# Prompt attention: query-key matmuls issued two heads at a time, with a new PSUM bank layout and new waits for banks 4 to 7

A Trainium2 kernel in raw Bass, reviewed for correctness before it was run.

## The reference

~~~python
import math
import jax, jax.numpy as jnp
from jax import lax
import numpy as np
D_MODEL = 1024
BATCH = 1
SEQ = 1024
DEPTH = 1
DEC_BATCH = 8
DEC_SEQ = 1
PAST_LEN = 8192
PAGE_SIZE = 128
D_MIX = D_MODEL
N_HEADS_A = 8
HEAD_DIM_A = 64
N_KV_A = 2
N_HEADS_IDX = 8
HEAD_DIM_IDX = 64
TOPK_MAX = 256
Q_BLOCK = 128
N_HEADS_R = 8
DK_R = 64
DV_R = (D_MIX - N_HEADS_A * HEAD_DIM_A) // N_HEADS_R
HGRN_CHUNK = 64
D_FF = 2816
LN_EPS = 1e-5
RMS_EPS = 1e-6
DN_ALPHA = (2 * DEPTH) ** 0.25
DN_BETA = (8 * DEPTH) ** -0.25
A_Q = N_HEADS_A * HEAD_DIM_A
A_KV = N_KV_A * HEAD_DIM_A
I_Q = N_HEADS_IDX * HEAD_DIM_IDX
I_K = HEAD_DIM_IDX
I_W = N_HEADS_IDX
R_QF = N_HEADS_R * DK_R
R_V = N_HEADS_R * DV_R
SPLIT_SIZES = (A_Q, A_KV, A_KV, I_Q, I_K, I_W, R_QF, R_QF, R_V, R_V)
SPLIT_POINTS = tuple(int(s) for s in np.cumsum(SPLIT_SIZES)[:-1])
D_IN = int(sum(SPLIT_SIZES))
kernel_name = "hymba_dsa_hgrn2_macaron_deepnorm_step"
F32 = jnp.float32
def layer_norm(x, g, b):
    x32 = x.astype(F32)
    mu = jnp.mean(x32, -1, keepdims=True)
    xc = x32 - mu
    var = jnp.mean(xc * xc, -1, keepdims=True)
    return (xc * lax.rsqrt(var + LN_EPS) * g.astype(F32) + b.astype(F32)).astype(x.dtype)
def swiglu(x, wg, wu, wd):
    return (jax.nn.silu(x @ wg) * (x @ wu)) @ wd
def ffn_sublayer(x, wg, wu, wd, g, b):
    return layer_norm(DN_ALPHA * x + 0.5 * swiglu(x, wg, wu, wd), g, b)
def split_projection(h, w_in):
    return jnp.split(h @ w_in, SPLIT_POINTS, axis=-1)
def gather_rows(rows, idx):
    return jax.vmap(lambda a, i: a[i])(rows, idx)
def indexer_scores(qi, wi, kidx, valid):
    logits = jnp.einsum('bqhd,bld->bqhl', qi.astype(F32), kidx.astype(F32)) * (HEAD_DIM_IDX ** -0.5)
    score = jnp.einsum('bqh,bqhl->bql', wi.astype(F32) * (N_HEADS_IDX ** -0.5), jax.nn.relu(logits))
    return jnp.where(valid, score, -jnp.inf)
def sparse_attend(q, k_sel, v_sel, valid):
    B, Q, H, DH = q.shape
    G = k_sel.shape[3]
    qg = q.astype(F32).reshape(B, Q, G, H // G, DH)
    s = jnp.einsum('bqgrd,bqkgd->bqgrk', qg, k_sel.astype(F32)) * (DH ** -0.5)
    s = jnp.where(valid[:, :, None, None, :], s, -jnp.inf)
    p = jax.nn.softmax(s, axis=-1)
    o = jnp.einsum('bqgrk,bqkgd->bqgrd', p, v_sel.astype(F32))
    return o.reshape(B, Q, H * DH).astype(q.dtype)
def hgrn_lower_bound(lb_param, layer):
    return jnp.cumsum(jax.nn.softmax(lb_param.astype(F32), axis=0), axis=0)[layer]
def hgrn2_recurrence(q, k, v, logf, s0, chunk):
    B, T, H, DK = q.shape
    DV = v.shape[-1]
    n = T // chunk
    def to_chunks(a):
        return a.reshape(B, n, chunk, H, a.shape[-1]).transpose(1, 0, 3, 2, 4)
    tri = jnp.tril(jnp.ones((chunk, chunk), bool))[None, None, :, :, None]
    def step(S, inp):
        qc, kc, vc, gc = inp
        b = jnp.cumsum(gc, axis=2)
        diff = b[:, :, :, None, :] - b[:, :, None, :, :]
        decay = jnp.exp(jnp.where(tri, diff, -jnp.inf))
        A = jnp.einsum('bhtd,bhsd,bhtsd->bhts', qc, kc, decay)
        o = jnp.einsum('bhts,bhse->bhte', A, vc) + jnp.einsum('bhtd,bhde->bhte', qc * jnp.exp(b), S)
        b_last = b[:, :, -1:, :]
        S = jnp.exp(b_last[:, :, 0, :])[..., None] * S + jnp.einsum('bhsd,bhse->bhde', kc * jnp.exp(b_last - b), vc)
        return S, o
    S, o = lax.scan(step, s0, (to_chunks(q), to_chunks(k), to_chunks(v), to_chunks(logf)))
    o = o.transpose(1, 0, 3, 2, 4).reshape(B, T, H, DV)
    return o, S
def hgrn2_branch(rq, rf, ri, rg, lb, norm_g, s0, chunk):
    B, T, _ = rq.shape
    f = lb + (1.0 - lb) * jax.nn.sigmoid(rf.astype(F32))
    logf = jnp.log(f)
    kk = 1.0 - f
    shp = (B, T, N_HEADS_R, DK_R)
    o, s_new = hgrn2_recurrence(rq.astype(F32).reshape(shp), kk.reshape(shp),
                                ri.astype(F32).reshape(B, T, N_HEADS_R, DV_R),
                                logf.reshape(shp), s0.astype(F32), chunk)
    o = o * lax.rsqrt(jnp.mean(o * o, -1, keepdims=True) + RMS_EPS)
    o = o.reshape(B, T, R_V) * norm_g.astype(F32) * jax.nn.silu(rg.astype(F32))
    return o.astype(rq.dtype), s_new.astype(rq.dtype)
def mixer_prompt(h, w_in, w_out, lb, norm_g):
    B, S, _ = h.shape
    q, k, v, qi, ki, wi, rq, rf, ri, rg = split_projection(h, w_in)
    q = q.reshape(B, S, N_HEADS_A, HEAD_DIM_A)
    k = k.reshape(B, S, N_KV_A, HEAD_DIM_A)
    v = v.reshape(B, S, N_KV_A, HEAD_DIM_A)
    qi = qi.reshape(B, S, N_HEADS_IDX, HEAD_DIM_IDX)
    n_sel = min(TOPK_MAX, S // 4)
    qbs = min(Q_BLOCK, S)
    nb = S // qbs
    key_pos = jnp.arange(S)
    def blocks(a):
        return a.reshape((B, nb, qbs) + a.shape[2:]).swapaxes(0, 1)
    def attend_block(args):
        q_b, qi_b, w_b, start = args
        pos = start + jnp.arange(qbs)
        valid = key_pos[None, :] <= pos[:, None]
        score = indexer_scores(qi_b, w_b, ki, valid[None])
        _, idx = lax.top_k(score, n_sel)
        flat = idx.reshape(B, qbs * n_sel)
        k_sel = gather_rows(k, flat).reshape(B, qbs, n_sel, N_KV_A, HEAD_DIM_A)
        v_sel = gather_rows(v, flat).reshape(B, qbs, n_sel, N_KV_A, HEAD_DIM_A)
        return sparse_attend(q_b, k_sel, v_sel, idx <= pos[None, :, None])
    starts = jnp.arange(nb, dtype=jnp.int32) * qbs
    o_attn = lax.map(attend_block, (blocks(q), blocks(qi), blocks(wi), starts))
    o_attn = o_attn.swapaxes(0, 1).reshape(B, S, A_Q)
    s0 = jnp.zeros((B, N_HEADS_R, DK_R, DV_R), F32)
    o_r, s_new = hgrn2_branch(rq, rf, ri, rg, lb, norm_g, s0, min(HGRN_CHUNK, S))
    m = jnp.concatenate([o_attn, o_r], axis=-1) @ w_out
    return m, k, v, ki, s_new
def mixer_sample(h, cache_k, cache_v, cache_kidx, state, page_table, w_in, w_out, lb, norm_g):
    B, T, _ = h.shape
    q, k, v, qi, ki, wi, rq, rf, ri, rg = split_projection(h, w_in)
    q = q.reshape(B, T, N_HEADS_A, HEAD_DIM_A)
    k = k.reshape(B, T, N_KV_A, HEAD_DIM_A)
    v = v.reshape(B, T, N_KV_A, HEAD_DIM_A)
    qi = qi.reshape(B, T, N_HEADS_IDX, HEAD_DIM_IDX)
    n_pages = page_table.shape[1]
    past = n_pages * PAGE_SIZE
    L = past + T
    n_sel = min(TOPK_MAX, L // 4)
    ki_past = cache_kidx[page_table].reshape(B, past, HEAD_DIM_IDX).astype(ki.dtype)
    ki_all = jnp.concatenate([ki_past, ki], axis=1)
    pos = past + jnp.arange(T)
    valid = jnp.arange(L)[None, :] <= pos[:, None]
    score = indexer_scores(qi, wi, ki_all, valid[None])
    _, idx = lax.top_k(score, n_sel)
    in_past = (idx < past)[..., None, None]
    pidx = jnp.minimum(idx, past - 1)
    phys = page_table[jnp.arange(B)[:, None, None], pidx // PAGE_SIZE]
    off = pidx % PAGE_SIZE
    nidx = jnp.clip(idx - past, 0, T - 1).reshape(B, T * n_sel)
    k_new = gather_rows(k, nidx).reshape(B, T, n_sel, N_KV_A, HEAD_DIM_A)
    v_new = gather_rows(v, nidx).reshape(B, T, n_sel, N_KV_A, HEAD_DIM_A)
    k_sel = jnp.where(in_past, cache_k[phys, off].astype(k.dtype), k_new)
    v_sel = jnp.where(in_past, cache_v[phys, off].astype(v.dtype), v_new)
    o_attn = sparse_attend(q, k_sel, v_sel, idx <= pos[None, :, None])
    o_r, s_new = hgrn2_branch(rq, rf, ri, rg, lb, norm_g, state, T)
    m = jnp.concatenate([o_attn, o_r], axis=-1) @ w_out
    return m, k, v, ki, s_new
def setup_inputs(seed: int = 0) -> dict:
    key = jax.random.key(seed)
    ks = jax.random.split(key, 32)
    n_pages = PAST_LEN // PAGE_SIZE
    n_used = DEC_BATCH * n_pages
    n_phys = n_used + max(1, n_used // 4)
    def nrm(k, shape, scale=1.0):
        return jax.random.normal(k, shape, F32) * scale
    def gain(k, shape):
        return 1.0 + 0.02 * jax.random.normal(k, shape, F32)
    page_table = jax.random.permutation(ks[0], n_phys)[:n_used].reshape(DEC_BATCH, n_pages).astype(jnp.int32)
    return {
        "x_prompt": nrm(ks[1], (BATCH, SEQ, D_MODEL)),
        "x_sample": nrm(ks[2], (DEC_BATCH, DEC_SEQ, D_MODEL)),
        "cache_k": nrm(ks[3], (DEPTH, n_phys, PAGE_SIZE, N_KV_A, HEAD_DIM_A)),
        "cache_v": nrm(ks[4], (DEPTH, n_phys, PAGE_SIZE, N_KV_A, HEAD_DIM_A)),
        "cache_kidx": nrm(ks[5], (DEPTH, n_phys, PAGE_SIZE, HEAD_DIM_IDX)),
        "state_hgrn": nrm(ks[6], (DEPTH, DEC_BATCH, N_HEADS_R, DK_R, DV_R), 0.5),
        "page_table": page_table,
        "w_in": nrm(ks[7], (DEPTH, D_MODEL, D_IN), D_MODEL ** -0.5),
        "w_out": nrm(ks[8], (DEPTH, D_MIX, D_MODEL), DN_BETA * D_MIX ** -0.5),
        "hgrn_lb": nrm(ks[9], (DEPTH + 1, R_QF)),
        "hgrn_norm_g": gain(ks[10], (DEPTH, R_V)),
        "ffn1_wg": nrm(ks[11], (DEPTH, D_MODEL, D_FF), D_MODEL ** -0.5),
        "ffn1_wu": nrm(ks[12], (DEPTH, D_MODEL, D_FF), D_MODEL ** -0.5),
        "ffn1_wd": nrm(ks[13], (DEPTH, D_FF, D_MODEL), DN_BETA * D_FF ** -0.5),
        "ffn2_wg": nrm(ks[14], (DEPTH, D_MODEL, D_FF), D_MODEL ** -0.5),
        "ffn2_wu": nrm(ks[15], (DEPTH, D_MODEL, D_FF), D_MODEL ** -0.5),
        "ffn2_wd": nrm(ks[16], (DEPTH, D_FF, D_MODEL), DN_BETA * D_FF ** -0.5),
        "ln1_g": gain(ks[17], (DEPTH, D_MODEL)),
        "ln1_b": nrm(ks[18], (DEPTH, D_MODEL), 0.02),
        "ln2_g": gain(ks[19], (DEPTH, D_MODEL)),
        "ln2_b": nrm(ks[20], (DEPTH, D_MODEL), 0.02),
        "ln3_g": gain(ks[21], (DEPTH, D_MODEL)),
        "ln3_b": nrm(ks[22], (DEPTH, D_MODEL), 0.02),
    }
def reference(x_prompt, x_sample, cache_k, cache_v, cache_kidx, state_hgrn, page_table,
              w_in, w_out, hgrn_lb, hgrn_norm_g,
              ffn1_wg, ffn1_wu, ffn1_wd, ffn2_wg, ffn2_wu, ffn2_wd,
              ln1_g, ln1_b, ln2_g, ln2_b, ln3_g, ln3_b):
    yp, ys = x_prompt, x_sample
    kp_l, vp_l, kip_l, sp_l = [], [], [], []
    ks_l, vs_l, kis_l, ss_l = [], [], [], []
    for l in range(DEPTH):
        lb = hgrn_lower_bound(hgrn_lb, l)
        hp = ffn_sublayer(yp, ffn1_wg[l], ffn1_wu[l], ffn1_wd[l], ln1_g[l], ln1_b[l])
        hs = ffn_sublayer(ys, ffn1_wg[l], ffn1_wu[l], ffn1_wd[l], ln1_g[l], ln1_b[l])
        mp, kp, vp, kip, sp = mixer_prompt(hp, w_in[l], w_out[l], lb, hgrn_norm_g[l])
        ms, ksn, vsn, kisn, ssn = mixer_sample(hs, cache_k[l], cache_v[l], cache_kidx[l], state_hgrn[l],
                                            page_table, w_in[l], w_out[l], lb, hgrn_norm_g[l])
        hp = layer_norm(DN_ALPHA * hp + mp, ln2_g[l], ln2_b[l])
        hs = layer_norm(DN_ALPHA * hs + ms, ln2_g[l], ln2_b[l])
        yp = ffn_sublayer(hp, ffn2_wg[l], ffn2_wu[l], ffn2_wd[l], ln3_g[l], ln3_b[l])
        ys = ffn_sublayer(hs, ffn2_wg[l], ffn2_wu[l], ffn2_wd[l], ln3_g[l], ln3_b[l])
        kp_l.append(kp); vp_l.append(vp); kip_l.append(kip); sp_l.append(sp)
        ks_l.append(ksn); vs_l.append(vsn); kis_l.append(kisn); ss_l.append(ssn)
    k_prompt = jnp.stack(kp_l)
    v_prompt = jnp.stack(vp_l)
    kidx_prompt = jnp.stack(kip_l)
    state_prompt = jnp.stack(sp_l)
    k_sample = jnp.stack(ks_l)
    v_sample = jnp.stack(vs_l)
    kidx_sample = jnp.stack(kis_l)
    state_sample = jnp.stack(ss_l)
    return (yp, ys, k_prompt, v_prompt, kidx_prompt, state_prompt, k_sample, v_sample, kidx_sample, state_sample)
_drawn_inputs = setup_inputs
def setup_inputs(seed=0):
    import zlib
    import numpy as np
    out = dict(_drawn_inputs(seed))
    spreads = {}
    factors = {'hgrn_norm_g': 23.426,
     'ln2_g': 2.817,
     'ln2_b': 2.911,
     'ln3_g': 7.572,
     'ln3_b': 7.774,
     'cache_k': 3.427,
     'cache_v': 2.736,
     'cache_kidx': 2.822}
    for name, (base, spread) in spreads.items():
        noise = np.random.default_rng([zlib.crc32(name.encode()), seed]).standard_normal(out[name].shape)
        drawn = base * np.exp(spread * noise) if base else spread * noise
        out[name] = __import__('jax').numpy.asarray(drawn.astype(out[name].dtype))
    for name, factor in factors.items():
        out[name] = (out[name] * factor).astype(out[name].dtype)
    return out
~~~

## The kernel before

This version passed the check below.

Parts that the change does not touch are left out, as marked.

~~~python
import math
from contextlib import ExitStack
import numpy as np
import concourse.bass as bass
from concourse import mybir
def build_decoder_step(nc, I, O):
    f32, u32, i32 = mybir.dt.float32, mybir.dt.uint32, mybir.dt.int32
    ALU, ACT, AX = mybir.AluOpType, mybir.ActivationFunctionType, mybir.AxisListType
    P = 128
    D = 1024
    DT = D // P
    SEQ, NB = 1024, 8
    TOK = SEQ + NB
    TG = 3
    TW = TOK // TG
    BLK = SEQ // P
    FF = 2816
    FT = FF // P
    SLAB = 256
    NSLAB = FF // SLAB
    H, HD, GRP = 8, 64, 2
    TOPK = 256
    PAGE, NPAGES, NPHYS = 128, 64, 640
    FIRST_TOPK = TOPK // P
    QB0, KB0, QI0, KI0, RQ0, RF0, RI0, RG0 = 0, 512, 768, 1280, 1352, 1864, 2376, 2888
    ALPHA = 2.0 ** 0.25
    LN_EPS, RMS_EPS = 1e-5, 1e-6
    NEG = -3.0e38
    MASKED = 1.0e30
    KSCALE = HD ** -0.5
    ctx = ExitStack()
    with ctx:
        def sb(name, shape, dt=f32):
            return ctx.enter_context(nc.sbuf_tensor(name, shape, dt))
        def sem(name):
            return ctx.enter_context(nc.semaphore(name))
        def dram(name, shape):
            return nc.dram_tensor(name, shape, f32, kind="Internal").ap()
        ACTS = sb("acts", [P, DT, TOK])
        BIG = sb("big", [P, FT * TOK])
        RING = sb("weight_ring", [P, 4, DT * SLAB])
        WD = sb("down_weights", [P, 2, FT * P])
        TMP = sb("tmp", [P, 4 * TOK])
        AUX = sb("aux", [P, 2048])
        PS = ctx.enter_context(nc.psum_tensor("ps", [P, 8, 512], f32))
        IDENT = sb("ident", [P, P])
        MEAN1 = sb("mean_ones", [P, P])
        HALF1 = sb("half_ones", [P, P])
        TRI = sb("tri", [P, P])
        ROW63 = sb("row63", [P, 2, NB])
        CAUSAL = sb("causal", [P, 2 * P])
        LEVELS = sb("level_masks", [P, 7, P], mybir.dt.uint8)
        PARAMS = sb("params", [P, 6, DT])
        LB = sb("lower_bound", [P, 4, 4])
        BITS = sb("bits", [P, 33], u32)
        IOTA = sb("iota_slots", [P, TOPK])
        SLOT = sb("slot", [P, 2])
        CAND = sb("candidate", [P, 10], u32)
        FOUND = sb("found", [P, 10], u32)
        REJ = sb("rejected", [P, 10], u32)
        CNT = sb("counts", [P, 10])
        SMALL = sb("small", [P, 240])
        PGI = sb("page_ids", [P, 4], i32)
        PGX = sb("page_rows", [P, 8, 4], u32)
        GIDX = sb("gather_rows", [P, 16], u32)
        HT = BIG[:, :].rearrange("p (f t) -> p f t", t=TOK)
        XIN = BIG[:, 0:9 * D].rearrange("p (b d) -> p b d", d=D)
        C4 = 4 * TOK
        QIT = BIG[:, 0:C4].rearrange("p (f t) -> p f t", t=TOK)
        QT = BIG[:, C4:2 * C4].rearrange("p (f t) -> p f t", t=TOK)
        RI = BIG[:, 2 * C4:2 * C4 + 4096].rearrange("p (b c) -> p b c", c=512)
        OTA, OTR = QIT, BIG[:, 2 * C4:3 * C4].rearrange("p (f t) -> p f t", t=TOK)
        RG = BIG[:, 3 * C4:3 * C4 + 9 * 512].rearrange("p (b c) -> p b c", c=512)
# ... lines 74 to 76 left out
        KV = BIG[:, o_kv:o_kv + 9 * 256].rearrange("p (b c) -> p b c", c=256)
        assert o_kv + 9 * 256 <= FT * TOK
        SQ = BIG[:, 3 * C4:3 * C4 + 2 * DT * TW].rearrange("p (u d t) -> p u d t", u=2, d=DT)
        SG = TMP[:, 0:TOK].rearrange("p (g t) -> p g t", t=TW)
        SUM = TMP[:, TOK:2 * TOK].rearrange("p (g t) -> p g t", t=TW)
        VAR = TMP[:, 2 * TOK:3 * TOK].rearrange("p (g t) -> p g t", t=TW)
        RSTD = TMP[:, 3 * TOK:4 * TOK].rearrange("p (g t) -> p g t", t=TW)
        XOUT = BIG[:, 0:2 * D].rearrange("p (u d) -> p u d", d=D)
# ... lines 85 to 107 left out
        MIX = [[(w_in, QI0, 256)], [(w_in, QI0 + 256, 256)], [(w_in, KB0, 256)], [(w_in, KI0, 72)],
# ... lines 109 to 120 left out
        EPS = SMALL[:, 232:236]
        MIXER = True
        KX = QT_ = BIG[:, C4:C4 + 4096].rearrange("p (u c) -> p u c", c=1024)
        KD = BIG[:, 2 * C4 + 2304:2 * C4 + 3072].rearrange("p (u c) -> p u c", c=384)
        KXT = BIG[:, 2 * C4:2 * C4 + 2048].rearrange("p (u c) -> p u c", c=1024)
        DPROD = BIG[:, 2 * C4 + 2048:2 * C4 + 2304].rearrange("p (u c) -> p u c", c=P)
        RELU = BIG[:, 3 * C4:3 * C4 + 2048].rearrange("p (u c) -> p u c", c=1024)
        QITOK = BIG[0:NB, 3 * C4 + 2048:3 * C4 + 2560].rearrange("p (h d) -> p h d", d=HD)
        QIPROD = BIG[0:NB, 3 * C4 + 2560:3 * C4 + 3072].rearrange("p (h d) -> p h d", d=HD)
        SCORE_AT = {b: P * sum(range(FIRST_TOPK + 1, b + 1)) for b in range(FIRST_TOPK, BLK)}
        WDF = WD[:, :, :].rearrange("p s c -> p (s c)")
# ... lines 132 to 134 left out
        RIS = WDF[0:NB, o_wd:o_wd + 512]
        SDEC = WDF[:, o_wd + 512:o_wd + 512 + 516].rearrange("p (g k) -> p g k", k=PAGE + 1)
        SDECF = WDF[:, o_wd + 512:o_wd + 512 + 516]
        HD3 = WDF[:, o_wd + 1028:o_wd + 1124].rearrange("p (w t b) -> p w t b", w=3, t=4)
        QB = WDF[:, o_wd + 1124:o_wd + 1252].rearrange("p (r h b) -> p r h b", r=2, h=H)
        assert o_wd + 1252 <= 2 * FT * P
        KIW = AUX[:, 0:9 * 72].rearrange("p (b c) -> p b c", c=72)
        WIS = AUX[:, 648:648 + 72].rearrange("p (b h) -> p b h", h=H)
        JUNK = BIG[:, o_kv + 2304:o_kv + 2560].bitcast(mybir.dt.uint8)
        DCMP = K3[:, 2, 9 * HD:9 * HD + 258].bitcast(mybir.dt.bfloat16).rearrange("p (g k) -> p g k", k=PAGE + 1)
        DEQ, DRK = TMP[:, 1540:2056], TMP[:, 2056:2572]
        DGT = TMP[:, 1024:1540]
        RESET = TMP[:, 2572:3088]
        o_hot = 2 * TOK
        DONE_HOT = BIG[:, o_hot:o_hot + 1024].rearrange("p (g r) -> p g r", r=TOPK)
        DRANK = BIG[:, o_hot + 1024:o_hot + 1540].rearrange("p (g k) -> p g k", k=PAGE + 1)
        DJUNK = BIG[:, o_hot + 1540:o_hot + 1540 + P]
        EQ, PRE, GT = TMP[:, 1024:2048], TMP[:, 2048:3072], TMP[:, 3072:4096]
        HQ, HF, HK = (BIG[:, TOK * i:TOK * (i + 1)] for i in range(3))
        PF, SF = BIG[:, 3 * TOK:3 * TOK + SEQ], TMP[:, 0:1024]
        LV = TMP[:, 1024:3072].rearrange("p (u t) -> p u t", t=SEQ)
        KTOK = TMP[:, 3072:4096].rearrange("p (c x) -> p c x", x=P)
        AT = AUX[:, :].rearrange("p (u c t) -> p u c t", u=2, c=BLK)
        SC = K3[:, 2, 0:9 * HD].rearrange("p (c e) -> p c e", e=HD)
        OSQ = LV[:, 0, :]
        SM = TMP[:, 0:2048].rearrange("p (u c) -> p u c", c=1024)
        PT = TMP[:, 2048:4096].rearrange("p (u c) -> p u c", c=1024)
        OTOK = AUX[:, 0:1024].rearrange("p (u c) -> p u c", c=512)
        KS = BIG[:, 2 * C4:2 * C4 + 2048].rearrange("p (j c) -> p j c", c=P)
        VS = BIG[:, 2 * C4 + 2048:2 * C4 + 4096].rearrange("p (j c) -> p j c", c=P)
        KTD = TMP[:, 0:2056].rearrange("p (b c) -> p b c", c=TOPK + 1)
        SDD = TMP[0:H, 2056:4112].rearrange("p (b c) -> p b c", c=TOPK + 1)
        PTD = AUX[:, 0:P].rearrange("p (j h) -> p j h", h=H)
        PTN = AUX[0:1, P:P + 64].rearrange("p (b h) -> p b h", h=H)
        QD = AUX[:, 192:256].rearrange("p (h b) -> p h b", b=NB)
        OD = AUX[0:H, 1024:2048].rearrange("p (b c) -> p b c", c=P)
        VN = K3[0:1, 2, 0:1024].rearrange("p (b c) -> p b c", c=P)
        S0 = BIG[:, C4:C4 + 2048].rearrange("p (t b e) -> p t b e", t=4, b=NB)
        VB = BIG[:, C4 + 2048:C4 + 4096].rearrange("p (t b e) -> p t b e", t=4, b=NB)
# ... lines 174 to 178 left out
        NORMG = sb("norm_g", [P, 512])
        WDEC = SMALL[:, 0:32].rearrange("p (g h) -> p g h", h=H)
        DCNT, GTC, PCC = SMALL[:, 32:36], SMALL[:, 36:40], SMALL[:, 40:48]
        NEED, EXCL, INCL = SMALL[:, 48:52], SMALL[:, 52:56], SMALL[:, 56:60]
        KEY, PG = SMALL[:, 64:80], SMALL[:, 80:96]
        NMX, MX = SMALL[:, 96:98], SMALL[:, 98:100]
        SUMS = SMALL[:, 104:120].rearrange("p (u h) -> p u h", h=H)
        RSUM = SMALL[:, 120:128]
        SS, SR = SMALL[:, 128:144], SMALL[:, 144:160]
        CGP, NEEDP = SMALL[:, 160:166], SMALL[:, 166:172]
        DL, SN = SMALL[0:NB, 172:180], SMALL[0:NB, 180:181]
        NF, DMX, DSUM = SMALL[0:H, 184:192], SMALL[0:H, 192:200], SMALL[0:H, 200:208]
        NFW = SMALL[0:H, 208:216]
        DSS = SMALL[0:NB, 216:224]
# ... lines 193 to 226 left out
        UNITS = [("f", "qi", 0 + j // 2, j % 2, tg, j) for j in range(4) for tg in range(TG)]
# ... lines 228 to 231 left out
        NRI = len(UNITS)
# ... lines 233 to 236 left out
        NBITS = 32
        EARLY = 4
        LOOPED = NBITS - 3 * EARLY
        def steps():
            return [(b, h) for b in range(BLK - 1, -1, -1) for h in range(H)]
        STEPS = steps()
        NPASS = 8
# ... lines 244 to 246 left out
        def pool_consts(pool, G, link):
# ... lines 248 to 269 left out
            G.memset(BITS[:, 32:33], 0).then_inc(maps_built, 1)
            with nc.allow_non_contiguous_dma(reason="page ids and bounds, one element per partition"):
                pool.dma_start(PGI[:, :], I["page_table"].rearrange("(g h) n -> (h n) g", h=2)).then_inc(pages_in, 16)
                for r in range(2):
                    pool.dma_start(LB[:, r, :], I["hgrn_lb"][r].rearrange("(t p) -> p t", p=P)).then_inc(lb_in, 16)
                pool.dma_start(NORMG[:, :], I["hgrn_norm_g"][0:1, :].to_broadcast([P, 512])).then_inc(lb_in, 16)
        def pool_mixer(pool, G, link):
# ... lines 277 to 290 left out
            with nc_ok:
# ... lines 292 to 328 left out
                pool.wait_ge(unit_out, NRI)
                pool.dma_start(q_s.rearrange("(t p) b -> p t b", p=P), QT[:, :, SEQ:TOK]).then_inc(q_out, 16)
                pool.dma_start(ri_s, RIS).then_inc(ri_out, 16)
                pool.wait_ge(unit_out, N2)
                for b in range(9):
                    rows = P if b < BLK else NB
                    G.tensor_tensor(RG[0:rows, b, :], RG[0:rows, b, :], NORMG[0:rows, :], ALU.mult).then_inc(rg_ready, 1)
                for t in range(4):
# ... lines 337 to 382 left out
        def pe_mixer(pe, cols, norm_stats):
            T, M = nc.tensor.transpose, nc.tensor.matmul
            loaded = [0]
            def unit(u):
                kind, name, m, a, x, _ = UNITS[u]
                n = MIX0 + m
                if u == 0 or UNITS[u - 1][2] != m:
                    pe.wait_ge(ring_in[n % 4], reach[n])
                if u >= 3:
                    pe.wait_ge(unit_out, u - 2)
                for k in range(DT):
                    if kind == "f":
                        w = RING[:, n % 4, :].rearrange("p (k c) -> p k c", c=SLAB)
                        last = M(PS[:, u % 3, 0:TW], w[:, k, P * a:P * a + P], ACTS[:, k, cols(x)],
                                 start=k == 0, stop=k == DT - 1)
                    else:
                        rows = P if x < BLK else NB
                        w = RING[:, n % 4, 0:DT * a].rearrange("p (k c) -> p k c", c=a)
                        last = M(PS[0:rows, u % 3, 0:a], ACTS[:, k, P * x:P * x + rows], w[:, k, :],
# ... lines 402 to 405 left out
            for b in range(9):
                rows = P if b < BLK else NB
                if b >= 2:
                    pe.wait_ge(k3_ready, b - 1)
# ... lines 410 to 424 left out
            def key_logits(r):
# ... lines 426 to 430 left out
                for j in range(8):
                    last = M(PS[:, 6 + r % 2, 32 * j:32 * j + 32], KXT[:, r % 2, P * j:P * j + P],
                             QB[:, :, :, 2 * gp:2 * gp + 2], start=True, stop=True)
                last.then_inc(dix_done, 1)
            pe.wait_ge(k3_ready, 9)
# ... lines 436 to 444 left out
            for i in range(6 * H):
                b, h = divmod(i, H)
                b += FIRST_TOPK
                if i >= 2:
                    pe.wait_ge(ix_relu, i - 1)
                rows = slice(64 * (h % 2), 64 * (h % 2) + 64)
                n = P * (b + 1)
                for c in range(0, n, 512):
                    last = M(PS[:, 4 + 2 * (i % 2) + c // 512, 0:min(512, n - c)], QIT[rows, h // 2, P * b:P * b + P],
                             K3[rows, 2, c:min(c + 512, n)], start=True, stop=True)
                last.then_inc(ix_done, 1)
            pe.wait_ge(ix_relu, 6 * H)
            def count(i):
                pe.wait_ge(dcmp_done, i + 1)
                M(PS[:, 3, 0:4], HALF1[:, :], DCNT, start=True, stop=True).then_inc(dcnt_done, 1)
            for i in range(N2 - N1):
                unit(N1 + i)
                if i % 2 == 0 and i // 2 < LOOPED:
                    count(i // 2)
            for u in range(N2, N2 + 6):
                unit(u)
            def select():
                pe.wait_ge(fin_a, 1)
                M(PS[:, 5, 0:4], HALF1[:, :], GTC, start=True, stop=True)
                M(PS[:, 5, 8:12], TRI[:, :], DRK.rearrange("p (g k) -> p g k", k=PAGE + 1)[:, :, PAGE], start=True, stop=True)\
                    .then_inc(fin_a_mm, 1)
                for u in range(N2 + 18, N2 + 21):
                    unit(u)
                pe.wait_ge(fin_b, 1)
                M(PS[:, 6, 0:4], TRI[:, :], DRK.rearrange("p (g k) -> p g k", k=PAGE + 1)[:, :, PAGE], start=True, stop=True)
                for half in range(2):
                    last = M(PS[0:H, 7, 4 * half:4 * half + 4], ROW63[:, half, :],
                             DGT.rearrange("p (g k) -> p g k", k=PAGE + 1)[:, :, PAGE], start=True, stop=True)
                last.then_inc(fin_b_mm, 1)
                for u in range(N2 + 21, N2 + 24):
                    unit(u)
                for gp in range(4):
# ... lines 482 to 484 left out
                    for sh in range(2):
                        for half in range(2):
                            rows = slice(64 * half, 64 * half + 64)
                            last = M(PS[:, 4 + 2 * (gp % 2) + half, 129 * sh:129 * sh + 129],
                                     DONE_HOT[rows, gp, P * sh:P * sh + P], DRANK[rows, gp, :], start=True, stop=True)
                    last.then_inc(fin_c_mm, 1)
                pe.wait_ge(fin_c_read, 4)
            for t in range(4):
# ... lines 493 to 498 left out
                for lv in range(NPASS):
                    if lv == 0:
                        pe.wait_ge(h_prep, t + 1)
                        if t:
                            pe.wait_ge(h_orow, t)
                    else:
                        pe.wait_ge(h_lev, 7 * t + lv)
                    for hd in range(2):
                        n = 2 * (NPASS * t + lv) + hd
                        if n >= 2:
                            pe.wait_ge(h_at, n - 1)
                        rows = slice(64 * hd, 64 * hd + 64)
                        for c in range(BLK):
                            k = (HK if lv == 0 else LV[:, lv % 2])[rows, P * c:P * c + P]
                            q = (HQ if lv == 0 else LV[:, lv % 2])[rows, P * c:P * c + P]
                            last = M(PS[:, 4 + 2 * hd + c // 4, P * (c % 4):P * (c % 4) + P], k, q, start=True, stop=True)
                        last.then_inc(h_mm, 1)
                pe.wait_ge(h_kt, t + 1)
                pe.wait_ge(h_at, 2 * NPASS * (t + 1))
                for c in range(BLK):
                    last = T(PS[:, 4 + c // 4, P * (c % 4):P * (c % 4) + P], LV[:, 0, P * c:P * c + P], IDENT[:, :])
                last.then_inc(h_kt_mm, 1)
                pe.wait_ge(h_ktok, t + 1)
                for c in range(BLK):
                    last = M(PS[:, 6 + c // 4, P * (c % 4):P * (c % 4) + P], KTOK[:, c, :], RI[:, c, P * t:P * t + P],
                             start=True, stop=True)
                last.then_inc(h_u, 1)
                for c in range(BLK):
                    if c:
                        pe.wait_ge(h_state, BLK * t + c)
                    for hd in range(2):
                        rows = slice(64 * hd, 64 * hd + 64)
                        out = PS[:, 4 + hd, HD * c:HD * c + HD]
                        e0 = P * t + HD * hd
                        last = M(out, AT[:, hd, c, :], RI[:, c, e0:e0 + HD], start=True, stop=c == 0)
                        if c:
                            last = M(out, LV[rows, 1, P * c:P * c + P], SC[rows, c, :], start=False, stop=True)
                last.then_inc(h_o, 1)
                if t == 2:
                    select()
            pe.wait_ge(h_orow, 4)
            def qk(i):
                b, h = STEPS[i]
                if i >= 2:
                    pe.wait_ge(at_sm, i - 1)
                rows = slice(64 * (h % 2), 64 * (h % 2) + 64)
                n = P * (b + 1)
                for c in range(0, n, 512):
                    last = M(PS[:, 4 + 2 * (i % 2) + c // 512, 0:min(512, n - c)], QT[rows, h // 2, P * b:P * b + P],
                             K3[rows, h // 4, c:min(c + 512, n)], start=True, stop=True)
                last.then_inc(at_qk, 1)
            def turn_probs(i):
                b, _ = STEPS[i]
                pe.wait_ge(at_exp, i + 1)
                if i:
                    pe.wait_ge(at_ptc, i)
                for j in range(b + 1):
                    last = T(PS[:, j // 4, P * (j % 4):P * (j % 4) + P], SM[:, i % 2, P * j:P * j + P], IDENT[:, :])
                last.then_inc(at_tr, 1)
            def pv(i):
                b, h = STEPS[i]
                pe.wait_ge(at_ptc, i + 1)
                if h == 0 and i:
                    pe.wait_ge(at_on, i // H)
                for j in range(b + 1):
                    c = P + HD * (h // 4)
                    last = M(PS[:, 2, HD * h:HD * h + HD], PT[:, i % 2, P * j:P * j + P], KV[:, j, c:c + HD],
                             start=j == 0, stop=j == b)
                last.then_inc(at_pv, 1)
            def turn_out_rows(bi):
                pe.wait_ge(at_on, bi + 1)
                if bi:
                    pe.wait_ge(at_otc, bi)
                for j in range(4):
                    last = T(PS[:, 3, P * j:P * j + P], OTOK[:, bi % 2, P * j:P * j + P], IDENT[:, :])
                last.then_inc(at_ott, 1)
            qk(0)
            for i in range(64):
                if i + 1 < 64:
                    qk(i + 1)
                turn_probs(i)
                if i:
                    pv(i - 1)
                if i >= H and i % H == 2:
                    turn_out_rows(i // H - 1)
            pv(63)
            turn_out_rows(7)
            pe.wait_ge(ks_in, 16 * 32)
            pe.wait_ge(at_sm, 64)
            for a in range(4):
                for j in range(4):
                    last = T(PS[:, 4 + a, P * j:P * j + P], KS[:, 4 * a + j, :], IDENT[:, :])
                last.then_inc(d_kt, 1)
            pe.wait_ge(ds_prod, 1)
            pe.wait_ge(at_otc, BLK)
            for t in range(4):
                last = M(PS[0:2, t, :], HALF1[:, 0:P:64], T2[:, t], start=True, stop=True)
            last.then_inc(ds_mm, 1)
            pe.wait_ge(d_ktc, 6)
            pe.wait_ge(qd_in, 32)
            pe.wait_ge(or2_ready, 1)
            for b in range(NB):
                last = M(PS[0:H, b, 0:TOPK + 1], QD[:, :, b], KTD[:, b, :], start=True, stop=True)
            last.then_inc(d_qk, 1)
            pe.wait_ge(d_p, 1)
            for b in range(NB):
                for half in range(2):
                    j = 2 * b + half
                    T(PS[:, 4, H * j:H * j + H], SDD[:, b, P * half:P * half + P], IDENT[0:H, 0:H])
                last = T(PS[0:1, 5, H * b:H * b + H], SDD[:, b, TOPK:TOPK + 1], IDENT[0:H, 0:H])
            last.then_inc(d_pt, 1)
            pe.wait_ge(d_ptc, 2)
            pe.wait_ge(vn_in, 16)
            for b in range(NB):
                out = PS[0:H, 6 + b // 4, P * (b % 4):P * (b % 4) + P]
                for half in range(2):
                    M(out, PTD[:, 2 * b + half, :], VS[:, 2 * b + half, :], start=half == 0, stop=False)
                last = M(out, PTN[:, b, :], VN[:, b, :], start=False, stop=True)
            last.then_inc(d_pv, 1)
            for b in range(BLK):
# ... lines 619 to 630 left out
            for d in range(DT):
# ... lines 632 to 635 left out
                for tg in range(TG):
                    if d >= 2:
                        pe.wait_ge(z_done, 24 + 3 * d + tg + 1 - 6)
                    elif d == 1 and tg == 0:
                        pe.wait_ge(d_od, 1)
                    for k in range(DT):
                        src = OTA[:, k, cols(tg)] if k < 4 else OTR[:, k - 4, cols(tg)]
                        last = M(PS[:, 3 * (d % 2) + tg, 0:TW], w[:, k, P * (d % 2):P * (d % 2) + P], src,
                                 start=k == 0, stop=k == DT - 1)
                    last.then_inc(y_done, 1)
            norm_stats(1)
        def act_mixer(act, A, link):
            act.wait_ge(lb_diff, 1)
            A(LB[:, 2, :], LB[:, 2, :], ACT.Sigmoid).then_inc(lb_sig, 1)
            def unit(u):
                kind, name, m, a, x, j = UNITS[u]
                act.wait_ge(unit_done, u + 1)
                rows = P if kind == "f" or x < BLK else NB
                width = TW if kind == "f" else a
                src = PS[0:rows, u % 3, 0:width]
                cols = slice(TW * x, TW * x + TW)
                func, scale = ACT.Copy, 1.0
                if name == "qi":
# ... lines 659 to 663 left out
                elif name == "q":
                    dst, scale = QT[:, j, cols], KSCALE
                elif name == "ri":
                    dst = RI[:, x, 256 * j:256 * j + 256] if x < BLK else RIS[:, 256 * j:256 * j + 256]
                elif name == "rg":
                    dst, func = RG[0:rows, x, 256 * j:256 * j + 256], ACT.Silu
                elif name == "rf":
                    if j and x == 0:
                        act.wait_ge(hf_free, j)
                    dst, func = HF[:, cols], ACT.Sigmoid
                else:
                    if j and x == 0:
                        act.wait_ge(hq_free, j)
                    dst = HQ[:, cols]
# ... lines 678 to 695 left out
            for u in range(N1, N2 + 6):
                if UNITS[u][1] == "rg" and UNITS[u - 1][1] == "ri":
                    act.wait_ge(ix_acc, 6 * H)
                    act.wait_ge(sn_ready, 1)
# ... lines 700 to 716 left out
            def expo(i):
                b, h = STEPS[i]
                act.wait_ge(at_sm, i + 1)
                if h == 0 and i >= 2 * H:
                    act.wait_ge(at_on, i // H - 1)
                s = SM[:, i % 2, 0:P * (b + 1)]
                A(s, s, ACT.Exp, bias=NMX[:, i % 2:i % 2 + 1], accum_out=SUMS[:, (i // H) % 2, h:h + 1])\
                    .then_inc(at_exp, 1)
            def copy(i):
                b, h = STEPS[i]
                n = P * (b + 1)
                act.wait_ge(at_tr, i + 1)
# ... lines 729 to 736 left out
            for i in range(64):
                if i + 1 < 64:
                    expo(i + 1)
                copy(i)
                if i >= H and i % H == 2:
                    out_rows(i // H - 1)
            out_rows(7)
# ... lines 744 to 775 left out
        def dve_mixer(dve, V, link, step, residual, norm):
            dve.wait_ge(lb_sig, 1)
            V.tensor_scalar(LB[:, 3, :], LB[:, 2, :], -1.0, 1.0, ALU.mult, ALU.add).then_inc(lb_ready, 1)
            def turned(b):
                rows = P if b < BLK else NB
                dve.wait_ge(k_turned, b + 1)
                V.tensor_copy(K3[:, :, P * b:P * b + rows],
                              PS[:, 4 + b % 2, 0:3 * P].rearrange("p (g t) -> p g t", t=P)[:, :, 0:rows]).then_inc(k3_ready, 1)
            for b in range(9):
                rows = P if b < BLK else NB
                dve.wait_ge(unit_out, 12 + 9 + b + 1)
                if b >= 2:
# ... lines 788 to 807 left out
            def reduce_keys(r):
                gp, sub = divmod(r, 8)
                dve.wait_ge(dix_done, r + 1)
                for half in range(2):
                    rows = slice(64 * half, 64 * half + 64)
                    ps = PS[rows, 6 + r % 2, 0:256].rearrange("p (k h s) -> p k h s", h=H, s=2)[:, :, :, half]
                    V.scalar_tensor_tensor(DPROD[rows, r % 2, :].rearrange("p (k h) -> p k h", h=H), ps, 0.0,
                                           WDEC[rows, gp:gp + 1, :].to_broadcast([64, 16, H]),
                                           ALU.max, ALU.mult).then_inc(dix_read, 1)
# ... lines 817 to 827 left out
            for i in range(6 * H):
# ... lines 829 to 834 left out
                if h == 0:
                    V.tensor_scalar(s, r, WIS[:, b, 0:1], None, ALU.mult).then_inc(ix_acc, 1)
                else:
                    V.scalar_tensor_tensor(s, r, WIS[:, b, h:h + 1], s, ALU.mult, ALU.add).then_inc(ix_acc, 1)
            link(V.memset(CAND[:, :], 0))
# ... lines 840 to 843 left out
            PER = 12
# ... lines 845 to 864 left out
            def select():
# ... lines 866 to 910 left out
                for b in range(FIRST_TOPK, BLK):
                    j, n, s = b - FIRST_TOPK, P * (b + 1), score(b)
                    T_ = cand[:, j:j + 1]
# ... lines 914 to 920 left out
            for t in range(4):
# ... lines 922 to 942 left out
                def mask(lv):
                    for hd in range(2):
                        dve.wait_ge(h_mm, 2 * (NPASS * t + lv) + hd + 1)
                        ps = PS[:, 4 + 2 * hd:6 + 2 * hd, :].rearrange("p u (c t) -> p (u c) t", t=P)
                        if lv == 0:
                            m = IDENT[:, :].unsqueeze(1).to_broadcast([P, BLK, P])
                            V.tensor_tensor(AT[:, hd], ps, m, ALU.mult).then_inc(h_at, 1)
                        else:
                            m = LEVELS[:, lv - 1, :].unsqueeze(1).to_broadcast([P, BLK, P])
                            dve.wait_ge(h_at, 2 * (NPASS * t + lv) + hd - 1)
                            V.copy_predicated(AT[:, hd], m, ps).then_inc(h_at, 1)
                if t:
                    dve.wait_ge(h_osq, t)
                level(1)
                if t < 3:
                    for i in range(LOOPED + EARLY * t, min(LOOPED + EARLY * t + EARLY, NBITS)):
                        one_bit(i, lambda ins, j: link(ins))
                mask(0)
# ... lines 961 to 972 left out
                for c in range(BLK):
                    for hd in range(2):
                        rows = slice(64 * hd, 64 * hd + 64)
                        u = PS[rows, 6 + c // 4, P * (c % 4) + HD * hd:P * (c % 4) + HD * hd + HD]
                        last = V.scalar_tensor_tensor(SC[rows, c + 1, :], SC[rows, c, :], PF[rows, P * c + P - 1:P * c + P],
# ... lines 978 to 980 left out
                    last.then_inc(h_state, 1)
                    dve.wait_ge(h_state, BLK * t + c + 1)
                V.engine_nop().then_inc(hq_free, 1)
                dve.wait_ge(h_osq, t + 1)
                V.tensor_reduce(SS, OSQ.rearrange("p (c e) -> p c e", e=HD), AX.X, ALU.add).then_inc(h_ss, 1)
                dve.wait_ge(h_sd, t + 1)
                link(V.reciprocal(SR, SR))
                dve.wait_ge(rg_ready, 9)
                rg = RG[:, 0:BLK, P * t:P * t + P].rearrange("p c (u e) -> p u c e", e=HD)
                for hd in range(2):
                    r = SR.rearrange("p (u c) -> p u c", u=2)[:, hd].unsqueeze(2).to_broadcast([P, BLK, HD])
                    last = V.tensor_tensor(rg[:, hd], rg[:, hd], r, ALU.mult)
                link(last)
                for hd in range(2):
                    last = V.tensor_tensor(rg[:, hd], rg[:, hd], PS[:, 4 + hd, :].rearrange("p (c e) -> p c e", e=HD), ALU.mult)
                last.then_inc(h_orow, 1)
                if t == 2:
                    dve.wait_ge(h_orow, 3)
                    select()
            dve.wait_ge(h_orow, 4)
            def biggest(i):
                b, h = STEPS[i]
                n = P * (b + 1)
                dve.wait_ge(at_qk, i + 1)
                if i >= 2:
                    dve.wait_ge(at_tr, i - 1)
                bias = score(b) if b >= FIRST_TOPK else CAUSAL[:, P * (1 - b):2 * P]
                ps = PS[:, 4 + 2 * (i % 2):6 + 2 * (i % 2), :].rearrange("p u c -> p (u c)")[:, 0:n]
                link(V.tensor_tensor_reduce(SM[:, i % 2, 0:n], ps, bias, 1.0, NEG, ALU.add, ALU.max,
                                            accum_out=MX[:, i % 2:i % 2 + 1]))
                V.tensor_scalar(NMX[:, i % 2:i % 2 + 1], MX[:, i % 2:i % 2 + 1], -1.0, None, ALU.mult).then_inc(at_sm, 1)
            def normalise(bi):
                dve.wait_ge(at_pv, H * (bi + 1))
                dve.wait_ge(at_exp, H * (bi + 1))
                if bi >= 2:
                    dve.wait_ge(at_ott, bi - 1)
                link(V.reciprocal(RSUM, SUMS[:, bi % 2, :]))
                V.tensor_tensor(OTOK[:, bi % 2, :].rearrange("p (h d) -> p h d", d=HD),
                                PS[:, 2, :].rearrange("p (h d) -> p h d", d=HD),
                                RSUM.unsqueeze(2).to_broadcast([P, H, HD]), ALU.mult).then_inc(at_on, 1)
            for i in range(64):
                biggest(i)
                if i and i % H == 0:
                    normalise(i // H - 1)
            normalise(7)
            dve.wait_ge(at_tr, 64)
            for g in range(GRP):
                rows = slice(64 * g, 64 * g + 64)
                V.tensor_copy(KTD[rows, :, TOPK:TOPK + 1], K3[rows, g, SEQ:TOK].unsqueeze(2)).then_inc(d_ktc, 1)
            dve.wait_ge(s0_in, 64)
            dve.wait_ge(vb_in, 16 * 8)
            for t in range(4):
                f, k, q = (HD3[:, w, t, :].unsqueeze(2).to_broadcast([P, NB, HD]) for w in range(3))
                V.tensor_tensor(T1[:, t], S0[:, t], f, ALU.mult)
                link(V.tensor_tensor(T2[:, t], VB[:, t], k, ALU.mult))
# ... lines 1036 to 1079 left out
        def _(sp):
            sp.dma_start(XIN[:, 0:BLK, :], I["x_prompt"][0].rearrange("(b p) d -> p b d", p=P)).then_inc(x_loaded, 16)
            sp.dma_start(XIN[0:NB, BLK, :], I["x_sample"][:, 0, :]).then_inc(x_loaded, 16)
            def ring(n, parts):
                if 4 <= n < MIX0 + 4:
                    sp.wait_ge(up_done, 6 * ((n - 4) // 2 + 1))
                elif n >= MIX0 + 4:
                    m = n - 4 - MIX0
                    if m < 14:
                        sp.wait_ge(unit_done, max(u for u in range(len(UNITS)) if UNITS[u][2] == m) + 1)
                    else:
                        sp.wait_ge(y_done, 24 + 6 * (m - 13))
                at = 0
# ... lines 1093 to 1131 left out
        def _(pe):
            def turn_in():
                pe.wait_ge(consts, 1)
                pe.wait_ge(x_loaded, 32)
                for b in range(9):
                    rows = P if b < BLK else NB
                    for half in range(2):
                        u = 2 * b + half
# ... lines 1140 to 1146 left out
            def cols(tg):
                return slice(TW * tg, TW * tg + TW)
            def up_slab(ff, s, odd, first):
                for j in range(2):
                    for tg in range(TG):
                        for u in range(2):
                            if j == 0 and tg == 0:
                                base = reach[ITEM0[ff] + 2 * odd + u]
                                pe.wait_ge(ring_in[2 * odd + u], 8 * (s - odd) + base)
                            if not (first and j == 0) and u == 0:
                                pe.wait_ge(h_done, 66 * ff + 6 * s + (3 * j - 3 + tg + 1))
                            w = RING[:, 2 * odd + u, :].rearrange("p (k c) -> p k c", c=SLAB)
# ... lines 1159 to 1163 left out
            def ffn(ff):
                ln = 2 * ff
                up_slab(ff, 0, 0, True)
                with pe.Fori(0, NSLAB // 2) as i:
                    up_slab(ff, 2 * i + 1, 1, False)
                    up_slab(ff, 2 * i + 2, 0, False)
                pe.wait_ge(h_done, 66 * ff + 3 * FT)
                def down(d, slot, first):
                    pe.wait_ge(wd_in[slot], 8 * (d - slot) + (16 * (4 * ff + 1)))
                    w = WD[:, slot, :].rearrange("p (f c) -> p f c", c=P)
                    for tg in range(TG):
# ... lines 1175 to 1179 left out
                        last.then_inc(y_done, 1)
                down(0, 0, True)
                down(1, 1, True)
                with pe.Fori(1, DT // 2) as i:
                    down(2 * i, 0, False)
                    down(2 * i + 1, 1, False)
                norm_stats(ln)
            def norm_stats(n):
                def mean(tg):
                    pe.wait_ge(ln_sum, 24 * n + DT * TG - TG + tg + 1)
                    nc.tensor.matmul(PS[:, tg, 0:TW], MEAN1[:, :], SUM[:, tg, :], start=True, stop=True)\
                        .then_inc(ln_mean, 1)
                def var(tg):
                    pe.wait_ge(ln_vs, 3 * n + tg + 1)
                    nc.tensor.matmul(PS[:, 3 + tg, 0:TW], MEAN1[:, :], VAR[:, tg, :], start=True, stop=True)\
                        .then_inc(ln_var, 1)
                for tg in range(TG):
# ... lines 1197 to 1199 left out
            def turn_out():
                for b in range(9):
                    rows = P if b < BLK else NB
                    for half in range(2):
                        u = 2 * b + half
# ... lines 1205 to 1222 left out
        def _(act):
            A = nc.scalar.activation
# ... lines 1225 to 1279 left out
            for b in range(9):
                rows = P if b < BLK else NB
                act.wait_ge(y_turned, 2 * b + 2)
                if b >= 2:
# ... lines 1284 to 1287 left out
        def _(dve):
            V = nc.vector
# ... lines 1290 to 1355 left out
        def _(pool):
            G = nc.gpsimd
# ... lines 1358 to 1397 left out
_INS = ["x_prompt", "x_sample", "cache_k", "cache_v", "cache_kidx", "state_hgrn", "page_table", "w_in", "w_out",
        "hgrn_lb", "hgrn_norm_g", "ffn1_wg", "ffn1_wu", "ffn1_wd", "ffn2_wg", "ffn2_wu", "ffn2_wd",
        "ln1_g", "ln1_b", "ln2_g", "ln2_b", "ln3_g", "ln3_b"]
_OUTS = [("y_prompt", (1, 1024, 1024)), ("y_sample", (8, 1, 1024)), ("k_prompt", (1, 1, 1024, 2, 64)),
# ... lines 1402 to 1404 left out
def kernel(**inputs):
# ... lines 1406 to 1409 left out
    for name in _INS:
        a = np.ascontiguousarray(inputs[name])
        arrays[name] = a
        ins[name] = nc.dram_tensor(name, a.shape, mybir.dt.from_np(a.dtype), kind="ExternalInput").ap()
    for name, shape in _OUTS:
        outs[name] = nc.dram_tensor("out_" + name, shape, mybir.dt.float32, kind="ExternalOutput").ap()
# ... lines 1416 to 1419 left out
~~~

## The change

The change issues the score matmuls of two neighbouring heads together. The even head sits on partitions 0-63 and the odd head on 64-127, so their 64-row matmuls alternate between the two row halves of the PE array and can overlap. Each head of a pair keeps its own two PSUM banks. When a query block has at most 512 keys, only one of the two is needed, and successive pairs alternate between them so that the next pair can be computed while the previous one is still being read. The next pair is issued after the transposes and the value product of the current step.

~~~diff
--- before.py
+++ after.py
@@ -536,18 +536,21 @@
                 last.then_inc(h_o, 1)
                 if t == 2:
                     select()
             pe.wait_ge(h_orow, 4)
-            def qk(i):
-                b, h = STEPS[i]
-                if i >= 2:
-                    pe.wait_ge(at_sm, i - 1)
-                rows = slice(64 * (h % 2), 64 * (h % 2) + 64)
+            def qk_pair(q):
+                b, h = STEPS[2 * q]
                 n = P * (b + 1)
+                if q:
+                    pe.wait_ge(at_sm, 2 * q if n > 512 or STEPS[2 * q - 1][0] > 3 else 2 * q - 2)
                 for c in range(0, n, 512):
-                    last = M(PS[:, 4 + 2 * (i % 2) + c // 512, 0:min(512, n - c)], QT[rows, h // 2, P * b:P * b + P],
-                             K3[rows, h // 4, c:min(c + 512, n)], start=True, stop=True)
-                last.then_inc(at_qk, 1)
+                    for e in range(2):
+                        rows = slice(64 * e, 64 * e + 64)
+                        k0 = 4 + 2 * e + (c // 512 if n > 512 else q % 2)
+                        last = M(PS[:, k0, 0:min(512, n - c)], QT[rows, h // 2, P * b:P * b + P],
+                                 K3[rows, h // 4, c:min(c + 512, n)], start=True, stop=True)
+                        if c + 512 >= n:
+                            last.then_inc(at_qk, 1)
             def turn_probs(i):
                 b, _ = STEPS[i]
                 pe.wait_ge(at_exp, i + 1)
                 if i:
@@ -571,15 +574,15 @@
                     pe.wait_ge(at_otc, bi)
                 for j in range(4):
                     last = T(PS[:, 3, P * j:P * j + P], OTOK[:, bi % 2, P * j:P * j + P], IDENT[:, :])
                 last.then_inc(at_ott, 1)
-            qk(0)
+            qk_pair(0)
             for i in range(64):
-                if i + 1 < 64:
-                    qk(i + 1)
                 turn_probs(i)
                 if i:
                     pv(i - 1)
+                if i % 2 == 0 and i + 2 < 64:
+                    qk_pair(i // 2 + 1)
                 if i >= H and i % H == 2:
                     turn_out_rows(i // H - 1)
             pv(63)
             turn_out_rows(7)
@@ -1004,9 +1007,10 @@
                 dve.wait_ge(at_qk, i + 1)
                 if i >= 2:
                     dve.wait_ge(at_tr, i - 1)
                 bias = score(b) if b >= FIRST_TOPK else CAUSAL[:, P * (1 - b):2 * P]
-                ps = PS[:, 4 + 2 * (i % 2):6 + 2 * (i % 2), :].rearrange("p u c -> p (u c)")[:, 0:n]
+                k0 = 4 + 2 * (i % 2) + (0 if n > 512 else i // 2 % 2)
+                ps = PS[:, k0:k0 + (2 if n > 512 else 1), :].rearrange("p u c -> p (u c)")[:, 0:n]
                 link(V.tensor_tensor_reduce(SM[:, i % 2, 0:n], ps, bias, 1.0, NEG, ALU.add, ALU.max,
                                             accum_out=MX[:, i % 2:i % 2 + 1]))
                 V.tensor_scalar(NMX[:, i % 2:i % 2 + 1], MX[:, i % 2:i % 2 + 1], -1.0, None, ALU.mult).then_inc(at_sm, 1)
             def normalise(bi):
~~~

## The check

The check is the build for the chip, then a run in the instruction-level simulator with its race detector on. The run must end, and the outputs must be finite and agree with the reference within bounds. The ways it can end:

A. it passes
B. a data race: two accesses to the same memory (SBUF, PSUM or DRAM) that nothing orders, a PSUM bank conflict among them
C. a semaphore race: a wait that different increments can meet, or an increment or clear that is not ordered with a wait and can change what the wait sees
D. deadlock or hang: instructions wait on each other for ever, whether the build finds the cycle, the simulator stops, or the run times out
E. NaN or inf turns up in an output or on the way
F. wrong values: finite, but they differ from the reference by more than the check allows
G. a read of memory that was never written or still holds another tile's data, or an access out of bounds
H. the build refuses the kernel: no space, an operand or instruction that the hardware rules do not allow, or a check of the builder such as low-precision accumulation
I. the chip stops the program with an error

## The review, before the run

**Banks 4 to 7, writer against reader.** PE writes bank `4 + 2 * e + (c // 512 if n > 512 else q % 2)`. DVE reads from `4 + 2 * (i % 2) + (0 if n > 512 else i // 2 % 2)`. With `i = 2q + e`, `i % 2` is e and `i // 2 % 2` is `q % 2`, so the two formulas agree. For n > 512 the reader spans two banks, at most 6:8. For n = 512 (b = 3) both sides take the single-bank form.

**Reuse of a bank.** DVE raises `at_sm` once per step, after the linked reduction that reads PSUM.
- Large pairs (b = 7 to 4, q = 0 to 15) wait for `at_sm >= 2q`, so every step of pair q-1 has been read.
- The transition is q = 16: `STEPS[31][0]` is 4, above 3, so the wait is 32 and all large pairs have been read.
- q = 17 has `STEPS[33][0]` = 3 and waits for 32. It writes banks 5 and 7, last used by pair 15, which 32 covers. Pair 16, perhaps still being read, is in 4 and 6.
- From there pair q waits for 2q-2, which covers pair q-2, the last user of its banks.

DVE therefore never reads a bank that PE is writing. Within a pair, DVE may start on the even head while PE still writes the odd head, but those are banks 4/5 against 6/7.

**Two row halves at once.** The Trainium skill's page "PSUM — Partial Sum Buffer" says that writes from different row tiles into one bank and quadrant collide. Here adjacent matmuls go to 4 then 6, and 5 then 7, so no bank is shared.

**`at_qk` counts.** The increment sits under `if c + 512 >= n`, once per e: two per pair, 64 in all. For n = 640 it falls at c = 512; for n = 512 at c = 0. The even head's increment precedes the odd head's, so `at_qk >= i + 1` still means step i is complete. The even head's c = 0 matmul carries no increment, but it precedes the one that does. The Trainium skill's page "TensorE: Matmul & The Clock Gate" states that matmuls finish in program order. The `h_o` matmuls already rely on one increment covering both row halves.

**Deadlock, the place that deserves the least trust.** At even i, PE runs `turn_probs(i)`, `pv(i - 1)`, then `qk_pair(i // 2 + 1)`, which waits at most for `at_sm >= i + 2`.
- That needs `biggest(i + 1)`, hence `at_qk >= i + 2` (pair i/2, issued at step i-2) and `at_tr >= i`. Both precede it.
- At i = 8, `normalise(0)` stands before `biggest(9)` and needs `at_pv >= 8`. `pv(7)` is issued in step 8 before `qk_pair(5)`, so it is met. Placing `qk_pair` ahead of `pv` would have hung here.
- `normalise(2)` needs `at_ott >= 1`, given at step 10. `turn_out_rows(0)` follows `qk_pair(6)`, which needs `biggest(11)` and `at_tr >= 10`, already given.
- ACT runs `expo(i + 1)` before `copy(i)`. The pair holding step i+1 was issued by PE step i-1 at the latest, so `turn_probs(i + 1)` can get its `at_ptc`.

The last pair is 31, issued at i = 60; `i + 2 < 64` stops the rest.

**Operands.** h is even, so `h // 2` and `h // 4` hold for h + 1 as well. Rows `64 * e` equal the former `64 * (h % 2)`.

**Entry and exit.** `h_orow` at 4 still guards the first writes; the former `qk(0)` and `qk(1)` also filled these four banks without a further wait. The later transposes into banks 4 to 7 still wait for `at_sm` 64.

**Other buffers.** SM, NMX and PT keep their waits. No score matmul moves later relative to the transposes, so a hidden reload over QT gains no new exposure.

**Numerics.** The products, single-shot accumulation and reduction width are unchanged. DVE reads only `0:n`, all of it written. The one-bank `rearrange` merges a dimension of size 1.

Chances: A 93%, B 2%, C 1%, D 2%, E 0.3%, F 0.7%, G 0.3%, H 0.5%, I 0.2%.

Forecast: A

## The result

The version passed the check. It also gave the right result on a Trainium2 chip.

## An earlier try

An earlier version of this change deadlocked:

~~~text
DeadlockException: Deadlock detected!
simulate(): machine quiescent with 43 timeline(s) still parked — deadlock:
  core 0 I-10045: parked on SemWait { wait: SyncWait { sync_type: semaphore, id: 213, ant_name: Some("at_out_copied"), wait_mode: sem_ge_imm, wait_value: Some(8), wait_reg: None }, receive_overhead_ns: 35 }
  core 0 I-10047: parked on DeviceAcquire { device: Engine { engine: Pool, component: WAIT_STAGE }, role: OTHER, parts: DeviceParts { mask: 65535, mode: 0 } }
  core 0 I-162: parked on SemWait { wait: SyncWait { sync_type: semaphore, id: 115, ant_name: Some("y_done"), wait_mode: sem_ge_imm, wait_value: Some(30), wait_reg: None }, receive_overhead_ns: 0 }
  core 0 I-3909: parked on DeviceAcquire { device: Engine { engine: PE, component: WAIT_STAGE }, role: OTHER, parts: DeviceParts { mask: 65535, mode: 0 } }
  core 0 I-3909: parked on SemWait { wait: SyncWait { sync_type: semaphore, id: 206, ant_name: Some("at_max"), wait_mode: sem_ge_imm, wait_value: Some(10), wait_reg: None }, receive_overhead_ns: 29 }
  core 0 I-3910: parked on DeviceAcquire { device: Engine { engine: PE, component: WAIT_STAGE }, role: OTHER, parts: DeviceParts { mask: 65535, mode: 0 } }
[cut]
~~~

From that version to this one:

~~~diff
--- before.py
+++ after.py
@@ -572,22 +572,22 @@
                 pe.wait_ge(at_on, bi + 1)
                 if bi:
                     pe.wait_ge(at_otc, bi)
                 for j in range(4):
                     last = T(PS[:, 3, P * j:P * j + P], OTOK[:, bi % 2, P * j:P * j + P], IDENT[:, :])
                 last.then_inc(at_ott, 1)
             qk_pair(0)
             for i in range(64):
                 turn_probs(i)
+                if i:
+                    pv(i - 1)
                 if i % 2 == 0 and i + 2 < 64:
                     qk_pair(i // 2 + 1)
-                if i:
-                    pv(i - 1)
                 if i >= H and i % H == 2:
                     turn_out_rows(i // H - 1)
             pv(63)
             turn_out_rows(7)
             pe.wait_ge(ks_in, 16 * 32)
             pe.wait_ge(at_sm, 64)
             for a in range(4):
                 for j in range(4):
                     last = T(PS[:, 4 + a, P * j:P * j + P], KS[:, 4 * a + j, :], IDENT[:, :])
~~~

## Which parts matter

Each of these was run through the same check:

- the change without its part at lines 582 to 582 (from `if i >= H and i % H == 2:`) of the kernel before: deadlocked ("DeadlockException: Deadlock detected! / simulate(): machine quiescent with 11 timeline(s) still parked — deadlock: /   core 0 I-162: parked on SemWait { wait: SyncWait { sync_type: semaphore, id: 115, ant_name: Some("y_done"), wait_mode: sem_ge_imm, wait_value: Some(30), wait_reg: None }, receive_overhead_ns: 0 }")

## Why

**The place of `qk_pair` in the loop.** Two runs bear on this.

The earlier try had `qk_pair(i // 2 + 1)` between `turn_probs(i)` and `pv(i - 1)`, and it deadlocked. The only difference from the passing version is that order. Its log shows PE parked on `at_max` with a wait value of 10. That fits `pe.wait_ge(at_sm, 2 * q ...)` with q = 5, which trip i = 8 issues since 8 // 2 + 1 = 5.

Code order on each engine in the earlier try:
- PE, trip 8: `turn_probs(8)`, `qk_pair(5)`, then `pv(7)`.
- DVE: `biggest(8)`, `normalise(0)`, then `biggest(9)`.

`qk_pair(5)` needs the tenth `at_sm`, which `biggest(9)` raises. `biggest(9)` stands behind `normalise(0)`, which holds at `dve.wait_ge(at_pv, H * (bi + 1))`, here 8. The eighth `at_pv` comes from `pv(7)`, which stands behind `qk_pair(5)`. That is the cycle.

In the passing version `pv(7)` comes first, and it does not need `biggest(9)` itself. It waits for `at_ptc` 8, which by its use belongs to `copy(7)`. ACT runs `expo(8)` before `copy(7)`, and the one wait in `expo(8)`, for `at_sm` 9, is met by `biggest(8)`, which precedes `normalise(0)`.

Before the change, the last `qk` issued ahead of `pv(7)` was `qk(9)`, which waited for `at_sm` 8, that is `biggest(7)`; `qk(11)`, which waited for `at_sm` 10, came in trip 10, after `pv(7)`. A large pair now waits for both heads of the previous pair, so in trip 8 the wait reaches past `normalise(0)`. From pair 17 on the wait is 2q - 2. At i = 32 that is 32, met by `biggest(31)`, so the same order there would not close this cycle (not run).

The run without the part at line 582 leaves out the inserted call, so only `qk_pair(0)` is issued. `turn_probs(2)` then needs `expo(2)`, `biggest(2)` and a third `at_qk` that never comes. This run shows that the call is needed; it says nothing about its position. The parked `y_done` wait for 30 appears in both logs. It fits the weight ring waiting for the output projection, which stands after attention on PE, and is a consequence.

**Reuse of banks 4 to 7.** Writer and reader use the same formula, since step i = 2q + e has `i % 2` = e and `i // 2 % 2` = `q % 2`. A large pair fills both banks of each head and waits for every read of the previous pair. Small pairs alternate banks and, from pair 17 on, wait for pair q - 2.

The joint is q = 16. `STEPS[31][0]` is 4, so the wait is 32 and pair 15 has been read from all four banks. A test on n alone would have given 30, and PE could write bank 6 while DVE still read step 31 there. Step 30 in bank 4 would already have been read, since `turn_probs(30)` comes first on PE and waits for `expo(30)`, which waits for `biggest(30)`. That slip was not run. Pair 17 waits for 32, which also covers pair 15 in banks 5 and 7.

**Two row halves.** In `qk_pair`, rows 0-63 always write banks 4 and 5, rows 64-127 always 6 and 7. The two row tiles never share a bank there.

**`at_qk`.** The test `if c + 512 >= n` fires once per head, even head first, so `at_qk >= i + 1` keeps its meaning.

The evidence does not settle whether the matmuls overlap as intended, since no timing is shown. The choice of 32 at pair 16 and the bank parity were not varied in any run.

## On a chip

The version also gave the right result on a Trainium2 chip; a right result does not by itself rule out a fault that depends on timing. The Trainium skill's page "PSUM — Partial Sum Buffer" says that two row tiles writing one bank and quadrant at once raise an error or silently give wrong sums; by the code, the even and odd heads never share a bank here. Whether the pairs overlap and save time on the chip rests on nothing shown.

## The review in hindsight

The forecast was right. The deciding step was the trace at i = 8: "`normalise(0)` stands before `biggest(9)` and needs `at_pv >= 8`. `pv(7)` is issued in step 8 before `qk_pair(5)`, so it is met." The review added that "Placing `qk_pair` ahead of `pv` would have hung here", and the earlier try did hang with that order, at the wait value of 10 that this trace gives.

One link was left implicit. The review followed the `at_ptc` wait of `turn_probs(i + 1)`, which for `turn_probs(8)` is the same count of 8 that `pv(7)` waits for, to `copy(7)` behind `expo(8)`, but it did not say that `biggest(8)`, which `expo(8)` waits for, stands ahead of `normalise(0)`. Issuing `pv(7)` first helps only because that chain ends ahead of `normalise(0)`. The link holds, so the conclusion stands.

The transition at q = 16 was worked out with numbers and agrees with the pass, though no run tested another wait value there.

## What to carry to other kernels

When work is grouped and a wait rises to cover the whole group, list what the other engine does in order up to the increment now waited for. Here one more step on DVE lay behind `normalise`, which needed a product that PE had yet to issue, and swapping two calls on PE decided between a hang and a pass. Check the trips where such a periodic step falls, not only an ordinary trip. In a deadlock log, look for the wait whose value can be counted back to a trip; the `y_done` wait appeared in two hangs with different causes.
